# A change to a kernel

A Trainium2 kernel in Tile for eight cores. Each change is traced through the code before it is run; then its result is given, and at the end why.

## The inputs

From the reference program:

~~~python
D_MODEL = 1024
BATCH = 1
SEQ = 1024
DEPTH = 1
HEAD_DIM = 64
ATT_HEADS = 8
ATT_WIDTH = ATT_HEADS * HEAD_DIM
RWKV_HEADS = 8
RWKV_WIDTH = RWKV_HEADS * HEAD_DIM
MIX_WIDTH = ATT_WIDTH + RWKV_WIDTH
D_FF = 2816
N_DIRS = 2
DECAY_LORA = 64
ICLR_LORA = 64
GATE_LORA = 128
DILATED_PATTERNS = ((128, 1), (512, 4), (2048, 16))
ROPE_THETA = 10000.0
NORM_EPS = 1e-6
GN_EPS = 64e-5
ATT_IN = 3 * ATT_WIDTH
RWKV_IN = 3 * RWKV_WIDTH + N_DIRS * DECAY_LORA + N_DIRS * ICLR_LORA + GATE_LORA
IN_WIDTH = ATT_IN + RWKV_IN
kernel_name = "hymba_rwkv7_dilated_macaron_block"
_drawn_inputs = setup_float32
def setup_float32(seed: int = 0) -> dict:
    key = jax.random.key(0)
    keys = iter(jax.random.split(key, 40))
    def rnd(shape, scale):
        return scale * jax.random.normal(next(keys), (DEPTH,) + shape, jnp.float32)
    def gain(shape):
        return 1.0 + rnd(shape, 0.05)
    def unif(shape, lo, hi):
        return jax.random.uniform(next(keys), (DEPTH,) + shape, jnp.float32, lo, hi)
    x = jax.random.normal(next(keys), (BATCH, SEQ, D_MODEL), jnp.float32)
    return {
        "x": x,
        "ffn1_pre_g": gain((D_MODEL,)),
        "ffn1_w_gate": rnd((D_MODEL, D_FF), D_MODEL ** -0.5),
        "ffn1_w_up": rnd((D_MODEL, D_FF), D_MODEL ** -0.5),
        "ffn1_w_down": rnd((D_FF, D_MODEL), D_FF ** -0.5),
        "ffn1_post_g": gain((D_MODEL,)),
        "mix_pre_g": gain((D_MODEL,)),
        "w_in": rnd((D_MODEL, IN_WIDTH), D_MODEL ** -0.5),
        "rwkv_mu_prev": unif((RWKV_IN,), 0.0, 0.5),
        "rwkv_mu_next": unif((RWKV_IN,), 0.0, 0.5),
        "rwkv_w0": unif((N_DIRS, RWKV_WIDTH), -4.0, 1.0),
        "rwkv_w2": rnd((N_DIRS, DECAY_LORA, RWKV_WIDTH), 0.5 * DECAY_LORA ** -0.5),
        "rwkv_a0": rnd((N_DIRS, RWKV_WIDTH), 0.3),
        "rwkv_a2": rnd((N_DIRS, ICLR_LORA, RWKV_WIDTH), 0.5 * ICLR_LORA ** -0.5),
        "rwkv_g2": rnd((GATE_LORA, RWKV_WIDTH), GATE_LORA ** -0.5),
        "rwkv_k_k": 0.85 + rnd((RWKV_WIDTH,), 0.05),
        "rwkv_k_a": gain((RWKV_WIDTH,)),
        "rwkv_r_k": rnd((RWKV_HEADS, HEAD_DIM), 0.1),
        "rwkv_lnx_w": gain((RWKV_WIDTH,)),
        "rwkv_lnx_b": rnd((RWKV_WIDTH,), 0.02),
        "attn_out_g": gain((ATT_WIDTH,)),
        "w_out": rnd((MIX_WIDTH, D_MODEL), MIX_WIDTH ** -0.5),
        "mix_post_g": gain((D_MODEL,)),
        "ffn2_pre_g": gain((D_MODEL,)),
        "ffn2_w_gate": rnd((D_MODEL, D_FF), D_MODEL ** -0.5),
        "ffn2_w_up": rnd((D_MODEL, D_FF), D_MODEL ** -0.5),
        "ffn2_w_down": rnd((D_FF, D_MODEL), D_FF ** -0.5),
        "ffn2_post_g": gain((D_MODEL,)),
    }
def setup_float32(seed=0):
    import zlib
    import numpy as np
    out = dict(_drawn_inputs(seed))
    spreads = {}
    factors = {'rwkv_w2': 4.219,
     'rwkv_k_k': 123.809,
     'rwkv_k_a': 2.857,
     'rwkv_lnx_w': 3.8,
     'rwkv_lnx_b': 23.374,
     'ffn2_post_g': 3.939,
     'attn_out_g': 3.042,
     'rwkv_r_k': 4.221}
    for name, (base, spread) in spreads.items():
        noise = np.random.default_rng([zlib.crc32(name.encode()), seed]).standard_normal(out[name].shape)
        drawn = base * np.exp(spread * noise) if base else spread * noise
        out[name] = __import__('jax').numpy.asarray(drawn.astype(out[name].dtype))
    for name, factor in factors.items():
        out[name] = (out[name] * factor).astype(out[name].dtype)
    return out
def setup_inputs():
    return {k: jnp.asarray(v).astype(jnp.bfloat16) for k, v in setup_float32(0).items()}
~~~

## The kernel

This version passes the check below. Parts that the changes do not touch are left out, as marked.

~~~python
import math
import ml_dtypes
import numpy as np
import concourse.bass as bass
from concourse import mybir
from concourse.libnrt import PhysicalAddress, logical_to_physical_core_id
from concourse.replica_groups import get_dma_mask_from_physical
A = mybir.AluOpType
F = mybir.ActivationFunctionType
X = mybir.AxisListType.X
BF = mybir.dt.bfloat16
F32 = mybir.dt.float32
GRP = [list(range(8))]
D, FF, H, HD, S = 1024, 2816, 8, 64, 1024
ALL = ("core_a", "core_b", "hbm")
CW = math.exp(-0.5)
KAPPA = 1.194731830736173
def _route(arm, src, dst):
    base = arm.logical - arm.logical % 8
    ps, pd = (logical_to_physical_core_id(base + r) for r in (src, dst))
    pa = PhysicalAddress.from_phys(pd)
    return dict(pid=pa.pnc, routing_id=pa.rid, dma_engine_mask=get_dma_mask_from_physical(ps, pd))
def _engines(arm, src, dst):
    return _route(arm, src, dst)["dma_engine_mask"].bit_count()
# ... lines 25 to 42 left out
def _consts():
    p = np.arange(128)
    ident = np.eye(128)
# ... lines 46 to 65 left out
    bias = np.array([-1e30, 0.0, 6.625, 10.5])[cnt]
    parts = dict(ident=ident, sel_r=sel_r, sel_k=sel_k, i64=i64,
                 mm=np.concatenate([-lt, le], 1), mn=np.concatenate([lt, le], 1), mx=-gt,
                 u0=np.concatenate(us[0:2], 1), u1=np.concatenate(us[2:4], 1),
                 cos=cosqk, sin=sinqk, bias=bias)
    off, o = {}, 0
    for k, v in parts.items():
        off[k] = (o, o + v.shape[1])
        o += v.shape[1]
    md = np.zeros((8, 8, 128))
    for j in range(8):
        md[j, j, :] = -1.0
    return np.concatenate(list(parts.values()), 1).astype(ml_dtypes.bfloat16), off, md.reshape(8, 1024).astype(ml_dtypes.bfloat16)
def kernel(tc, ins, outs):
    nc = tc.nc
    PE, V, ACT, G, SP = nc.tensor, nc.vector, nc.scalar, nc.gpsimd, nc.sync
# ... lines 82 to 84 left out
    mdram = nc.inline_tensor(mdata, name="kmd")
    ncon = cdata.shape[1]
    EARLY = off['cos'][0]
    from contextlib import ExitStack
    with ExitStack() as top:
# ... lines 90 to 95 left out
        xs2 = wp1.tile([128, 2, D], BF, name="xs2")
        pid = SP.partition_id()
        par = pid % 2
        for j in range(2):
            o_ = par * 128 if j == 0 else 128 - par * 128
            SP.dma_start(out=xs2[:, j, :], in_=ins["x"][0][bass.ds(o_, 128), :])
        xs = xs2[:, 0, :]
        con = cp.tile([128, EARLY], BF, name="con")
        ACT.dma_start(out=con[:, 0:128], in_=cdram[:, 0:128])
        def C(k):
            a, b = off[k]
            return con[:, a:b] if b <= EARLY else con2[:, a - EARLY:b - EARLY]
        mhalf = cp.tile([128, 8], F32, name="mhalf")
        G.memset(mhalf[:], -0.5)
        def gcol(name, eng=SP):
            b = cp.tile([128, 8], BF, name=name + "_gb")
            eng.dma_start(out=b[:], in_=ins[name][0].rearrange("(k p) -> p k", p=128))
            return b
        def grow(name, n=D, pool=cp):
            t = pool.tile([128, n], BF, name=name + "_gr")
            SP.dma_start(out=t[:], in_=ins[name][0:1, :].broadcast_to([128, n]))
            return t
        gp1 = gcol("ffn1_pre_g", ACT)
        gp1f = cp.tile([128, 8], F32, name="gp1f")
        G.tensor_copy(gp1f[:], gp1[:])
        yall = cp.tile([128, 8, 128], BF, name="yall")
        SYNC = mybir.DependencyInfo(mybir.DependencyClass.Sync, mybir.DependencyReason.DATA)
        NOSYNC = mybir.DependencyInfo(mybir.DependencyClass.NoSync, mybir.DependencyReason.DATA)
        def after(d_, trig):
            tc.add_manual_dep(d_.ins, trig.ins.name, SYNC, reason="collective first")
        def gate(trig):
            g = sp.tile([1, 1], F32, name="gate_t", bufs=4)
            m = G.memset(g[:], 0.0)
            tc.add_manual_dep(m.ins, trig.ins.name, NOSYNC, reason="behind the send")
            return m
        def rstd_of(ss):
            v = sp.tile([128, 1], F32, name="rs_v", bufs=2)
            V.scalar_tensor_tensor(v[:], ss[:, 0:1], 1e-6, ss[:, 1:2], A.add, A.add)
            r = sp.tile([128, 1], F32, name="rs_r", bufs=2)
            G.tensor_tensor(r[:], v[:], mhalf[:, 0:1], A.pow)
            return r
        def warm(alloc, rhs, n):
            t = alloc()
            for _ in range(n):
                PE.matmul(t[:], C("ident"), rhs, start=True, stop=True)
        HH = [slice(0, 512), slice(512, 1024)]
        def sumsq(srcs):
            ss = sp.tile([128, 2], F32, name="ss", bufs=2)
            for i in range(2):
                junk = sp.tile([128, 512], BF, name="junk", bufs=2)
                ACT.activation(junk[:], srcs[i], F.Square, scale=1.0 / 32, accum_out=ss[:, i:i + 1])
            return ss
        def transpose_in(xn, gb, psum, tag):
            hT = []
            for i in range(2):
                pt = psum.tile([128, 4, 128], BF, name="ptr", tag=tag)
                for k in range(4):
                    PE.transpose(pt[:, k, :], xn[i][:, k * 128:(k + 1) * 128], C("ident"))
                t = sp.tile([128, 4, 128], BF, name=f"hT{i}")
                d_ = V.tensor_tensor(t[:], pt[:], gb[:, 4 * i:4 * i + 4].unsqueeze(2).broadcast_to([128, 4, 128]), A.mult)
                hT.append(t)
                evac = d_
            return (lambda k: hT[k // 4][:, k % 4, :]), evac
        def postnorm(pf, gq, src, scale, dst):
            pg, ss = [], sumsq([p[:] for p in pf])
            for i in range(2):
                t = sp.tile([128, 512], F32, name="pn_t", bufs=2)
                V.scalar_tensor_tensor(t[:], pf[i][:], scale, gq[:, HH[i]], A.mult, A.mult)
                pg.append(t)
            r = rstd_of(ss)
            for i in range(2):
                V.scalar_tensor_tensor(dst[i][:], pg[i][:], r[:], src[:, HH[i]], A.mult, A.add)
            def fin(keep, then):
                for i in range(2):
                    d_ = V.scalar_tensor_tensor(keep[:, HH[i]], pg[i][:], r[:], src[:, HH[i]], A.mult, A.add)
                    tc.add_manual_dep(d_.ins, then.ins.name, NOSYNC, reason="the projection first")
            return fin
        wi = wip.tile([128, 8, 3456], BF, name="wi")
        F1 = [(0, 2), (2, 3), (5, 3), (8, 3)]
        src_g = ins["ffn1_w_gate"][0].rearrange("(k p) n -> p k n", p=128)
        src_u = ins["ffn1_w_up"][0].rearrange("(k p) n -> p k n", p=128)
        src_d = ins["ffn1_w_down"][0].rearrange("(c p) n -> p c n", p=128)
        wgu = []
        for i, (f0, nf) in enumerate(F1):
            t = wp1.tile([128, 2, 8, nf * 128], BF, name=f"wgu{i}")
            wgu.append(t)
        wd1 = wp1.tile([128, 11, D], BF, name="wd1")
        win = ins["w_in"][0].rearrange("(k p) n -> p k n", p=128)
        prow = cp.tile([16, 128], BF, name="prow")
        G.memset(prow[:], 0.0)
        wbd = cp.tile([128, 2, 128], BF, name="wbd")
        G.memset(wbd[:], 0.0)
        w0r = cp.tile([1, 128], BF, name="w0r")
        g2s = cp.tile([128, 64], BF, name="g2s")
        lnw, lnb, ago = (cp.tile([128, 64], BF, name=n_) for n_ in ("lnw", "lnb", "ago"))
        gpm, gp2 = cp.tile([128, 8], BF, name="gpm"), cp.tile([128, 8], BF, name="gp2")
        gq1 = wp1.tile([128, D], BF, name="gq1")
        on128, on64 = cp.tile([128, 128], BF, name="on128"), cp.tile([64, 1], BF, name="on64")
        on1, onf = cp.tile([1, 128], BF, name="on1"), cp.tile([128, 128], F32, name="onf")
# ... lines 195 to 218 left out
        def load(o_, i_, n=2):
            d_ = SP.dma_start(out=o_, in_=i_)
            for _ in range(min(n, len(small))):
                a_, b_ = small.pop(0)
                SP.dma_start(out=a_, in_=b_)
            return d_
        def load_wi(a_, b_, g=None):
            d_ = load(wi[:, :, a_:b_], win[:, :, a_:b_], 3)
            if g is not None:
                after(d_, g)
# ... lines 229 to 239 left out
        fall = [wp1.tile([128, 512], BF, name=f"fall{i}") for i in range(2)]
        fmine = [wp1.tile([128, 512], BF, name=f"fmine{i}") for i in range(2)]
        h1 = sp.tile([128, D], F32, name="h1")
        with tc.psum_pool(name="f1a", bufs=1) as pfp, tc.psum_pool(name="f1b", bufs=3) as ps:
            hT2 = wp1.tile([128, 8, 2, 128], BF, name="hT2")
            for j in range(2):
                pt = ps.tile([128, 8, 128], BF, name="ptr", tag="gu")
# ... lines 247 to 255 left out
            rdf, rbc = wp1.tile([128, 2, 128], F32, name="rdf"), wp1.tile([128, 2, 128], F32, name="rbc")
            for j in range(2):
                ss = sp.tile([128, 1], F32, name="ss1", bufs=2)
                junk = wp1.tile([128, D], BF, name="junk1", bufs=2)
                ACT.activation(junk[:], xs2[:, j, :], F.Square, scale=1.0 / 32, accum_out=ss[:])
                V.tensor_scalar(ss[:], ss[:], 1e-6, None, A.add)
                r = sp.tile([128, 1], F32, name="rs_r", bufs=2)
                G.tensor_tensor(r[:], ss[:], mhalf[:, 0:1], A.pow)
                V.tensor_scalar(rdf[:, j], C("ident"), r[:], None, A.mult)
            aT = wp1.tile([128, 11, 256], BF, name="aT1")
            gus = []
            for i, (f0, nf) in enumerate(F1):
                for j in range(nf):
                    gu = ps.tile([128, 2, 256], F32, name="gu")
# ... lines 270 to 274 left out
                    if f0 + j == 1:
                        pr = pfp.tile([128, 256], F32, name="pr")
# ... lines 277 to 280 left out
                    for c, gu in gus:
                        gn = wp1.tile([128, 2, 256], F32, name="gn", bufs=2)
                        V.tensor_tensor(gn[:], gu[:], rbc[:].rearrange("p a b -> p (a b)").unsqueeze(1).broadcast_to([128, 2, 256]), A.mult)
                        sl = wp1.tile([128, 256], BF, name="sl", bufs=2)
# ... lines 285 to 287 left out
            pf2 = [[pfp.tile([128, 512], F32, name=f"pf{j}{i}") for i in range(2)] for j in range(2)]
            def down(j, hh, last=True):
                for c in range(11):
                    PE.matmul(pf2[j][hh][:], aT[:, c, 128 * j:128 * j + 128],
                              wd1[:, c, hh * 512:(hh + 1) * 512], start=(c == 0), stop=(c == 10 and last))
            with tc.collective(replica_groups=GRP, shared_outs=[f_[:] for f_ in fall], sems=2, stream="pair") as cc:
                for hh in range(2):
                    down(1, hh)
                    if hh == 0:
                        ACT.activation(fmine[hh][:], pf2[1][hh][:], F.Copy)
                    else:
                        V.tensor_copy(fmine[hh][:], pf2[1][hh][:])
                for arm in tc.SwitchCoreId([mybir.EngineType.Pool], n=128):
                    me = arm.logical % 8
                    for hh in range(2):
                        trig = cc.remote_dma(fall[hh][:], fmine[hh][:], remote_sem=cc.sems[hh], **_route(arm, me, me ^ 1))
                    for hh in range(2):
                        cc.wait_inc(cc.sems[hh], _engines(arm, me ^ 1, me), acquire=[fall[hh][:]])
                g1 = G.tensor_copy(sp.tile([1, 1], BF, name="gate_b")[:], fmine[1][0:1, 0:1])
            for hh in range(2):
                down(0, hh, False)
            for hh in range(2):
                PE.matmul(pf2[0][hh][:], C("ident"), fall[hh][:], start=False, stop=True)
            for o in (2048, 0, 512, 1024):
                load_wi(o, o + 512, g1)
            warm(lambda: ps.tile([128, 512], F32, name="wu", tag="gu"), fall[1][:], 15)
            pcp = ps.tile([128, 16], BF, name="pcp", tag="gu")
            PE.transpose(pcp[:], prow[:], con[0:16, 0:16])
            pcol, pcb, cen = cp.tile([128, 16], F32, name="pcol"), cp.tile([128, 16], BF, name="pcb"), cp.tile([128, 5], F32, name="cen")
            ACT.activation(pcol[:], pcp[:], F.Copy)
            ACT.activation(pcb[:], pcp[:], F.Copy)
            G.tensor_tensor(cen[:, 0:3], pcol[:, 0:3], pcol[:, 3:6], A.add)
            G.tensor_tensor(cen[:, 3:5], pcol[:, 6:10:2], pcol[:, 7:10:2], A.add)
            G.tensor_scalar(cen[:], cen[:], -1.0, 1.0, A.mult, A.add)
            a0c, kkc, kac = (pcol[:, i:i + 1] for i in range(10, 13))
            omka = cp.tile([128, 1], F32, name="omka")
            G.tensor_scalar(omka[:], kac, -1.0, 1.0, A.mult, A.add)
            dum = sp.tile([1, 1], F32, name="dum")
            hb = [sp.tile([128, 512], BF, name=f"hb{i}") for i in range(2)]
# ... lines 327 to 331 left out
        ex2 = ex2s.enter_context(tc.sbuf_pool(name="ex2", bufs=1, reuse_waits="tile"))
        con2 = ex.tile([128, ncon - EARLY], BF, name="con2")
        mdt = ex.tile([8, 1024], BF, name="mdt")
        everyR = ex2.tile([128, 8, 192], BF, name="everyR")
        everyA = ex.tile([128, 8, 196], BF, name="everyA")
        lall = ex2.tile([128, 8, 3, 130], BF, name="lall")
        mineR = wip.tile([128, 8, 192], BF, name="mineR")
        mineA = wip.tile([128, 8, 196], BF, name="mineA")
        lm = wip.tile([128, 3, 130], BF, name="lm")
        lt_ = wip.tile([128, 384], BF, name="lt_")
        G.memset(lm[:], 0.0)
        qT, kT = ex.tile([128, 1024], BF, name="qT"), ex.tile([128, 1024], BF, name="kT")
        for t in (qT, kT):
            G.memset(t[64:128, :], 0.0)
        G.memset(kT[64:72, :], 1.0)
        G.memset(mineA[:, :, 192:196], 1.0)
        HF = [slice(0, 64), slice(64, 128)]
        v3 = lambda ap: ap.rearrange("p (a b) -> p a b", b=128)
        c16 = lambda ap: ap.rearrange("p (c t) -> p c t", t=64)
        cs = lambda c: slice(64 * c, 64 * c + 64)
        hs = lambda h: slice(512 * h, 512 * h + 512)
        bc = lambda k, n: C(k).unsqueeze(1).broadcast_to([128, n, off[k][1] - off[k][0]])
        def E(name, shape=(128, 1024), dt=BF):
            pool = ex if name in ("dv", "zv", "sgd", "prod", "AR", "be", "ka", "DC") else ex2
            return pool.tile(list(shape), dt, name=name, tag=dict(tmp="th", kka="kx").get(name, name))
        with tc.psum_pool(name="zps", bufs=7) as zp, tc.psum_pool(name="zpt", bufs=1) as zpt:
            hT, evac = transpose_in(hb, gpm, zp, "zt")
            rz = rstd_of(sumsq([t[:] for t in hb]))
            ACT.activation(dum[:], rz[0:1, :], F.Sigmoid)
            keep(h1, evac)
            def zcols(o, n, behind=None):
                zt = zp.tile([128, 512], F32, name="zt")
                for k in range(8):
                    d_ = PE.matmul(zt[:, 0:n], hT(k), wi[:, k, o:o + n], start=(k == 0), stop=(k == 7))
                    if behind is not None and k == 0:
                        tc.add_manual_dep(d_.ins, behind.ins.name, NOSYNC, reason="lora first")
                return zt
            zt = zcols(3072, 384)
            ACT.activation(lt_[:], zt[:, 0:384], F.Copy, scale=rz[:])
            def zout(o, dst, on_act, behind=None):
                zt = zcols(o, 512, behind)
                z3 = zt[:].rearrange("p (c d) -> p c d", d=64)
                if on_act:
                    ACT.activation(dst, z3, F.Copy, scale=rz[:])
                else:
                    V.tensor_scalar(dst, z3, rz[:], None, A.mult)
            zout(1536, mineR[:, :, 0:64], False)
            zl = zpt.tile([128, 3, 128], BF, name="zl")
            for l in range(3):
                zt_i = PE.transpose(zl[:, l, :], lt_[:, 128 * l:128 * l + 128], C("ident"))
            for l in range(3):
                ACT.activation(lm[:, l, 1:129], zl[:, l, :], F.Copy, scale=cen[:, l:l + 1])
            for l in range(3):
                V.scalar_tensor_tensor(lm[:, l, 2:130], zl[:, l, :], pcol[:, l:l + 1], lm[:, l, 2:130], A.mult, A.add)
                V.scalar_tensor_tensor(lm[:, l, 0:128], zl[:, l, :], pcol[:, 3 + l:4 + l], lm[:, l, 0:128], A.mult, A.add)
            with tc.collective(replica_groups=GRP, shared_outs=[everyR[:], lall[:], everyA[:]], sems=3) as cc:
                r1, r2, r3 = cc.sems
                cc.remote_dma_broadcast_einops(lall[:].rearrange("p r l f -> p r (l f)"), lm[:].rearrange("p l f -> p (l f)"),
                                               remote_sem=r2, repeat="R p f -> S p R f")
                for j, o in ((2, 2560), (1, 2048)):
                    zout(o, mineR[:, :, 64 * j:64 * j + 64], True, zt_i)
                cc.remote_dma_broadcast_einops(everyR[:], mineR[:], remote_sem=r1, rearrange="R p S f -> S p R f")
                g1 = gate(cc.last_trigger)
                after(SP.dma_start(out=con2[:], in_=cdram[:, EARLY:]), g1)
                after(SP.dma_start(out=mdt[:], in_=mdram[:, :]), g1)
                dkr, dv = E("dkr", (128, 2, 3, 128)), E("dv", (64, 3, 64))
                for j, (rk, v_) in enumerate(((pcol[:, 6:7], pcol[0:64, 8:9]), (pcol[:, 7:8], pcol[0:64, 9:10]), (cen[:, 3:4], cen[0:64, 4:5]))):
                    V.tensor_scalar(dkr[:, 0, j], C("sel_k"), rk, None, A.mult)
                    V.tensor_scalar(dkr[:, 1, j], C("sel_r"), rk, None, A.mult)
                    V.tensor_scalar(dv[:, j], C("i64")[0:64], v_, None, A.mult)
                zout(0, mineA[:, :, 0:64], False)
                cc.wait_inc(r2, 16, acquire=[lall[:]])
                cc.wait_inc(r1, 16, acquire=[everyR[:]])
                ZU = lambda shape=(128, 512), dt=F32: zp.tile(list(shape), dt, name="zt")
                tc.no_sync_barrier()
                V.tensor_tensor(lall[:, 1:8, :, 1], lall[:, 1:8, :, 1], lall[:, 0:7, :, 129], A.add)
                V.tensor_tensor(lall[:, 0:7, :, 128], lall[:, 0:7, :, 128], lall[:, 1:8, :, 0], A.add)
                th, sgd = E("th"), E("sgd")
                ACT.activation(v3(th[:]), lall[:, :, 0, 1:129], F.Tanh)
                sgw = E("sgw", (128, 8, 128))
                for hh in range(2):
                    pl = ZU((128, 4, 128))
                    PE.matmul(pl[:], on1[:], w0r[:].unsqueeze(1).broadcast_to([1, 4, 128]), start=True, stop=False)
                    for i in range(4):
                        PE.matmul(pl[:, i, :], th[:, 512 * hh + 128 * i:512 * hh + 128 * i + 128], wbd[:, 0, :], start=False, stop=(i == 3))
                    ACT.activation(sgw[:, 4 * hh:4 * hh + 4, :], pl[:], F.Sigmoid)
                aa = E("aa")
                for hh in range(2):
                    pl = ZU()
                    PE.matmul(pl[:], wbd[:, 1, :], lall[:, 4 * hh:4 * hh + 4, 1, 1:129], start=True, stop=True)
                    ACT.activation(aa[:, hs(hh)], pl[:], F.Sigmoid, bias=a0c)
                ACT.activation(v3(sgd[:]), lall[:, :, 2, 1:129], F.Sigmoid)
                EI, Ei, EX = E("EI"), E("Ei"), E("EX")
                pd = []
                for q in range(4):
                    pl = ZU((128, 2, 2, 128))
                    for i in range(2):
                        for dd in range(2):
                            PE.matmul(pl[HF[dd], i].rearrange("p a b -> p (a b)"), sgw[:, 2 * q + i, HF[dd]], C("u%d" % dd), start=True, stop=True)
                    ACT.activation(v3(EX[:])[:, 2 * q:2 * q + 2], pl[:, :, 1], F.Exp, scale=-CW)
                    pd.append(pl)
                zout(512, mineA[:, :, 64:128], True)
                zrk, zv = E("zrk", (128, 1026)), E("zv", (64, 1026))
                for t in (zrk, zv):
                    G.memset(t[:, 0:1], 0.0)
                    G.memset(t[:, 1025:1026], 0.0)
                pt = ZU((128, 1024), BF)
                for i in range(8):
                    PE.transpose(pt[:, 128 * i:128 * i + 128], everyR[:, i, 0:128], C("ident"))
                V.tensor_copy(zrk[:, 1:1025], pt[:])
                pt = ZU((64, 1024), BF)
                for i in range(8):
                    PE.transpose(pt[:, 128 * i:128 * i + 128], everyR[:, i, 128:192], C("ident"))
                V.tensor_copy(zv[:, 1:1025], pt[:])
                TAPS = ((0, 0), (2, 1), (1, 2))
                K2, R2, sqk = E("K2"), E("R2"), E("sqk")
                for hh in range(2):
                    pk = ZU()
                    for i, j in TAPS:
                        PE.matmul(pk[:], dkr[:, 0, j], zrk[:, 512 * hh + (0, 2, 1)[j]:512 * hh + (0, 2, 1)[j] + 512], start=(j == 0), stop=(j == 2))
                    V.tensor_copy(K2[:, hs(hh)], pk[:])
                    ACT.activation(sqk[:, hs(hh)], pk[:], F.Square, scale=kkc)
                kx = E("kx")
                kxi = V.tensor_scalar(kx[:], K2[:], kkc, None, A.mult)
                for hh in range(2):
                    pk = ZU()
                    for i, j in TAPS:
                        PE.matmul(pk[:], dkr[:, 1, j], zrk[:, 512 * hh + (0, 2, 1)[j]:512 * hh + (0, 2, 1)[j] + 512], start=(j == 0), stop=(j == 2))
                    ACT.activation(R2[:, hs(hh)], pk[:], F.Copy)
                pss = ZU((128, 8))
                for i in range(8):
                    PE.matmul(pss[:, i:i + 1], sqk[0:64, 128 * i:128 * i + 128], on64[:], start=True, stop=True)
                ssm = E("ssm", (128, 8), F32)
                V.tensor_scalar(ssm[:], pss[:], 1e-24, None, A.max)
                for q, pl in enumerate(pd):
                    ACT.activation(v3(EI[:])[:, 2 * q:2 * q + 2], pl[:, :, 0], F.Exp, scale=-CW)
                    ACT.activation(v3(Ei[:])[:, 2 * q:2 * q + 2], pl[:, :, 0], F.Exp, scale=CW)
                DC = E("DC", (128, 16), F32)
                V.tensor_copy(DC[0:64], c16(EI[0:64])[:, :, 63])
                V.tensor_copy(DC[64:128], c16(EI[64:128])[:, :, 0])
                rdg = E("rdg", (128, 8, 128))
                rinv = []
                for hh in range(2):
                    q4 = slice(4 * hh, 4 * hh + 4)
                    G.tensor_tensor(ssm[:, q4], ssm[:, q4], mhalf[:, q4], A.pow)
                    V.tensor_tensor(rdg[:, q4], bc("ident", 4), ssm[:, q4].unsqueeze(2).broadcast_to([128, 4, 128]), A.mult)
                    pl = ZU()
                    PE.matmul(pl[:], on128[:], rdg[:, q4, :], start=True, stop=True)
                    rinv.append(pl)
                kk, kka, kd, tmp = E("kk"), E("kka"), E("kd"), E("tmp")
                AR = E("AR", (128, 16, 2, 64))
                be, ka = E("be"), E("ka")
                G.tensor_scalar(tmp[:], aa[:], kac, omka[:], A.mult, A.add)
                for hh in range(2):
                    V.tensor_tensor(kk[:, hs(hh)], kx[:, hs(hh)], rinv[hh][:], A.mult)
                V.tensor_tensor(kka[:], kk[:], aa[:], A.mult)
                V.tensor_tensor(AR[:, :, 0, :], c16(kk[:]), c16(EX[:]), A.mult)
                V.tensor_tensor(be[:], kka[:], Ei[:], A.mult)
                V.tensor_tensor(AR[:, :, 1, :], c16(R2[:]), c16(EI[:]), A.mult)
                V.tensor_tensor(kd[:], K2[:], tmp[:], A.mult)
                V.tensor_tensor(ka[:], kd[:], Ei[:], A.mult)
                prod = E("prod")
                G.tensor_tensor(prod[:], R2[:], kd[:], A.mult)
                zout(1024, mineA[:, :, 128:192], False)
                cc.remote_dma_broadcast_einops(everyA[:], mineA[:], remote_sem=r3, rearrange="R p S f -> S p R f")
                trig = gate(cc.last_trigger)
                cc.wait_inc(r3, 16, acquire=[everyA[:]])
        ex2s.close()
        wins.close()
        pre = top.enter_context(tc.sbuf_pool(name="pre", bufs=1, side="right", reuse_waits="tile"))
        G2 = [(0, 4), (4, 4), (8, 4), (12, 4), (16, 6)]
        s2g = ins["ffn2_w_gate"][0].rearrange("(k p) n -> p k n", p=128)
        s2u = ins["ffn2_w_up"][0].rearrange("(k p) n -> p k n", p=128)
        s2d = ins["ffn2_w_down"][0].rearrange("(c p) n -> p c n", p=128)
        gqm, gq2 = grow("mix_post_g", pool=pre), grow("ffn2_post_g", pool=pre)
        wo = pre.tile([128, 8, D], BF, name="wo_t")
        for s_ in range(2):
            d_ = SP.dma_start(out=wo[64 * s_:64 * s_ + 64], in_=ins["w_out"][0][512 * s_:512 * s_ + 512, :].rearrange(
                "(c d) n -> d c n", d=64))
            after(d_, trig)
        w2 = []
        def load_gu(i, pool, trig):
            f0, nf = G2[i]
            t = pool.tile([128, 2, 8, nf * 128], BF, name=f"w2gu{i}")
            for u, sr in enumerate((s2g, s2u)):
                after(SP.dma_start(out=t[:, u], in_=sr[:, :, f0 * 128:(f0 + nf) * 128]), trig)
            w2.append(t)
        NPRE = 3
        for i in range(NPRE):
            load_gu(i, pre, trig)
        with ExitStack() as mx:
# ... lines 523 to 526 left out
            TAG = dict(
                       lg="t2", osq="t1", WU="Nr", base="Xb", ysq="Kt", Ys="t3", oa="t3",  rdg="f", prod="f", aa="g",
                       X0="X", X1="X", X2="X", X3="X", X4="X", X5="X", Y1="Y", Y2="Y", Y3="Y", Y4="Y",
                       Rc="R", R1="R", R2i="R", R3="R", R4="R", R5="R")
            def B(name, shape=(128, 1024), dt=BF):
                t = TAG.get(name, name)
                return bp.tile(list(shape), dt, name=name, tag=t, bufs=2 if t in "XYR" else 1)
            def U(shape=(128, 512), dt=F32):
                return pu.tile(list(shape), dt, name="u", tag="u")
            def PA(shape=(128, 512), dt=F32):
                return pa.tile(list(shape), dt, name="pa", tag="pa")
            def mm(o, l, r, start=True, stop=True):
                PE.matmul(o, l, r, start=start, stop=stop)
            def each(fn, per, evac):
                nb = 512 // per
                for b in range(16 // nb):
                    pw = U((128, nb, per))
                    for c in range(nb):
                        for dd in range(2):
                            fn(pw[HF[dd], c, :], HF[dd], b * nb + c)
                    evac(pw, slice(b * nb, (b + 1) * nb))
            o_b = off["bias"][0] - EARLY
            junk2 = B("junk2", (128, 512))
            nm, nm2 = B("nm", (128, 8), F32), B("nm2", (128, 2, 8), F32)
            P = B("P", (128, 8, 1024))
# ... lines 552 to 568 left out
            def att_exp(n):
                for _ in range(min(n, len(exp_todo))):
                    kt, hh = exp_todo.pop(0)
                    sT = PA()
                    y0 = o_b + 896 - 128 * kt + 512 * hh
                    PE.matmul(sT[:], C("ident"), con2[:, y0:y0 + 512], start=True, stop=False)
                    PE.matmul(sT[:], kT[:, 128 * kt:128 * kt + 128], qT[:, hs(hh)], start=False, stop=True)
                    ACT.activation(P[:, kt, hs(hh)], sT[:], F.Exp, scale=0.125 / KAPPA)
# ... lines 577 to 584 left out
            def evn(pw, s_):
                ACT.activation(Nr[:, s_, :], pw[:], F.Copy)
                G.tensor_tensor(NT[:, s_, :], Nr[:, s_, :], bc("mn", 4), A.mult)
# ... lines 588 to 591 left out
            tc.add_manual_dep(t1i.ins, xi[-1].ins.name, NOSYNC, reason="rwkv first")
# ... lines 593 to 621 left out
            def tok(src, dst, dve):
                pw = U((128, 16, 64), BF)
                for c in range(16):
                    for dd in range(2):
                        PE.transpose(pw[HF[dd], c, :], src(HF[dd], c), C("i64")[HF[dd]])
                if dve:
                    V.tensor_copy(dst, pw[:])
                else:
                    ACT.activation(dst, pw[:], F.Copy)
# ... lines 631 to 699 left out
            WU = B("WU", (128, 16, 2, 64))
# ... lines 701 to 703 left out
            PT, Q = B("PT", (128, 16, 64)), B("Q", (128, 16, 64), F32)
            each(lambda o, p, c: mm(o, WU[p, c, 0, :], Bt[p, c, :]), 64,
                 lambda pw, s_: V.tensor_tensor(PT[:, s_, :], bc("i64", 8), pw[:], A.subtract))
            def qf(o, p, c):
                mm(o, Kt[p, c, :], Vt[p, c, :], True, False)
                mm(o, Bt[p, c, :], WU[p, c, 1, :], False, True)
            each(qf, 64, lambda pw, s_: V.tensor_tensor(Q[:, s_, :], pw[:], DC[:, s_].unsqueeze(2).broadcast_to([128, 8, 64]), A.mult))
            att_exp(2)
            GT = B("GT", (128, 16, 64))
# ... lines 713 to 717 left out
            Yp = [py.tile([128, 4, 64], F32, name=f"Yp{i}") for i in range(2)]
            def yout(c):
                j = c // 2
                pos = (0, j - 2) if 2 <= j < 6 else (1, j if j < 2 else j - 4)
                o = Yp[pos[0]][64 * (c % 2):64 * (c % 2) + 64, pos[1], :]
                mm(o, NT[:, c, 64:128], Vt[:, c, :], True, False)
                mm(o, MT[:, c, 64:128], WU[:, c, 1, :], False, False)
                mm(o, GT[:, c, :], Sa[:, c, :], False, True)
# ... lines 726 to 760 left out
            with tc.collective(replica_groups=GRP, shared_outs=[yall[:]], sems=1) as cc:
                (r1,) = cc.sems
                cc.remote_dma_broadcast_einops(yall[:], ymine[:], remote_sem=r1, rearrange="R p S f -> S p R f")
                trig = cc.last_trigger
                cc.wait_inc(r1, 16, acquire=[yall[:]])
        exs.close()
        with tc.sbuf_pool(name="wp2", bufs=1, reuse_waits="tile") as wp2:
            for i in range(NPRE, len(G2)):
                load_gu(i, wp2, trig)
            wd2 = wp2.tile([128, 22, D], BF, name="wd2")
# ... lines 771 to 773 left out
            h2 = sp.tile([128, D], F32, name="h2")
            with tc.psum_pool(name="ops", bufs=1) as op:
                yT = []
                for i in range(2):
                    pt = op.tile([128, 4, 128], BF, name=f"pty{i}")
                    for c in range(4):
                        PE.transpose(pt[:, c, :], yall[:, 4 * i + c, :], C("ident"))
                    t = sp.tile([128, 4, 128], BF, name=f"hT{i}")
# ... lines 782 to 786 left out
                po = [op.tile([128, 512], F32, name=f"po{i}") for i in range(2)]
# ... lines 788 to 790 left out
                hb = [sp.tile([128, 512], BF, name=f"hb{i}") for i in range(2)]
                keep = postnorm(po, gqm, h1, 1.0, hb)
            with tc.psum_pool(name="f2a", bufs=1) as pfp, tc.psum_pool(name="f2b", bufs=4) as ps:
# ... lines 794 to 797 left out
                rdf = wp2.tile([128, 128], F32, name="rdf")
                V.tensor_scalar(rdf[:], C("ident"), r[:], None, A.mult)
                rbc = wp2.tile([128, 128], F32, name="rbc")
                aT = wp2.tile([128, 22, 128], BF, name="aT2")
                for i, (f0, nf) in enumerate(G2):
                    for j in range(0, nf, 2):
                        gu = ps.tile([128, 2, 2, 128], F32, name="gu")
# ... lines 805 to 809 left out
                        if i + j == 0:
                            pr = ps.tile([128, 128], F32, name="pr", tag="gu")
                            PE.matmul(pr[:], onf[:], rdf[:], start=True, stop=True)
                            V.tensor_copy(rbc[:], pr[:])
                        gn = wp2.tile([128, 2, 2, 128], F32, name="gn", bufs=2)
                        V.tensor_tensor(gn[:], gu[:], rbc[:].unsqueeze(1).unsqueeze(1).broadcast_to([128, 2, 2, 128]), A.mult)
                        sl = wp2.tile([128, 2, 128], BF, name="sl2", bufs=2)
                        ACT.activation(sl[:], gn[:, 0], F.Silu)
                        G.tensor_tensor(aT[:, f0 + j:f0 + j + 2, :], sl[:], gn[:, 1], A.mult)
                pf = [pfp.tile([128, 512], F32, name=f"pf{i}") for i in range(2)]
# ... lines 820 to 822 left out
                ob = [sp.tile([128, 512], BF, name=f"hb{i}") for i in range(2)]
                postnorm(pf, gq2, h2, 0.5, ob)
        with tc.sbuf_pool(name="fin", bufs=1) as fp:
            oall = [fp.tile([128, 8, 512], BF, name=f"oall{i}") for i in range(2)]
            with tc.collective(replica_groups=GRP, shared_outs=[o[:] for o in oall], sems=2) as cc:
                for arm in tc.SwitchCoreId([mybir.EngineType.Pool, mybir.EngineType.SP], n=128):
# ... lines 829 to 831 left out
                    if me == 0:
                        for i in range(2):
                            cc.wait_inc(cc.sems[i], sum(_engines(arm, r, 0) for r in range(8)), acquire=[oall[i][:]])
                        for i in range(2):
                            SP.dma_start(out=out[0].rearrange("(r p) n -> p r n", p=128)[:, :, hs(i)], in_=oall[i][:])
~~~

## The check

Each version is built for the chip and then run in the instruction-level simulator with its race detector on. The run must end, and the outputs must be finite and agree with the reference within bounds. A version can fail by a data race, a semaphore race, a deadlock, NaN or inf, wrong values, a read of memory that it has not written, or a refusal by the build. The simulator fills memory that was never written with NaN and refuses most reads of bytes that still belong to an earlier tile. Tile gives a tile its slot at its first write; tiles of one tag take their slots in the order in which the code first writes them, while other ready work may be reordered; a deadlock over slots is found when the kernel is built.

## Change 1, to the kernel above

~~~diff
--- before.py
+++ after.py
@@ -119,6 +119,18 @@
         gp1f = cp.tile([128, 8], F32, name="gp1f")
         G.tensor_copy(gp1f[:], gp1[:])
         yall = cp.tile([128, 8, 128], BF, name="yall")
+        class Ordered:
+            def __init__(self, eng):
+                self.eng, self.last = eng, None
+            def __getattr__(self, name):
+                fn = getattr(self.eng, name)
+                def call(*a, **k):
+                    d_ = fn(*a, **k)
+                    if self.last is not None:
+                        tc.add_manual_dep(d_.ins, self.last.ins.name, NOSYNC, reason="in order")
+                    self.last = d_
+                    return d_
+                return call
         SYNC = mybir.DependencyInfo(mybir.DependencyClass.Sync, mybir.DependencyReason.DATA)
         NOSYNC = mybir.DependencyInfo(mybir.DependencyClass.NoSync, mybir.DependencyReason.DATA)
         def after(d_, trig):
@@ -341,9 +353,6 @@
         lt_ = wip.tile([128, 384], BF, name="lt_")
         G.memset(lm[:], 0.0)
         qT, kT = ex.tile([128, 1024], BF, name="qT"), ex.tile([128, 1024], BF, name="kT")
-        for t in (qT, kT):
-            G.memset(t[64:128, :], 0.0)
-        G.memset(kT[64:72, :], 1.0)
         G.memset(mineA[:, :, 192:196], 1.0)
         HF = [slice(0, 64), slice(64, 128)]
         v3 = lambda ap: ap.rearrange("p (a b) -> p a b", b=128)
@@ -354,6 +363,7 @@
         def E(name, shape=(128, 1024), dt=BF):
             pool = ex if name in ("dv", "zv", "sgd", "prod", "AR", "be", "ka", "DC") else ex2
             return pool.tile(list(shape), dt, name=name, tag=dict(tmp="th", kka="kx").get(name, name))
+        oPE, oV, oACT, oG = (Ordered(e_) for e_ in (nc.tensor, nc.vector, nc.scalar, nc.gpsimd))
         with tc.psum_pool(name="zps", bufs=7) as zp, tc.psum_pool(name="zpt", bufs=1) as zpt:
             hT, evac = transpose_in(hb, gpm, zp, "zt")
             rz = rstd_of(sumsq([t[:] for t in hb]))
@@ -404,24 +414,63 @@
                 cc.wait_inc(r1, 16, acquire=[everyR[:]])
                 ZU = lambda shape=(128, 512), dt=F32: zp.tile(list(shape), dt, name="zt")
                 tc.no_sync_barrier()
+                PE, V, ACT, G = oPE, oV, oACT, oG
                 V.tensor_tensor(lall[:, 1:8, :, 1], lall[:, 1:8, :, 1], lall[:, 0:7, :, 129], A.add)
                 V.tensor_tensor(lall[:, 0:7, :, 128], lall[:, 0:7, :, 128], lall[:, 1:8, :, 0], A.add)
-                th, sgd = E("th"), E("sgd")
+                th, sgd, sgw, aa = E("th"), E("sgd"), E("sgw", (128, 8, 128)), E("aa")
+                zrk, zv = E("zrk", (128, 1026)), E("zv", (64, 1026))
+                for t in (zrk, zv):
+                    G.memset(t[:, 0:1], 0.0)
+                    G.memset(t[:, 1025:1026], 0.0)
+                pls = []
                 ACT.activation(v3(th[:]), lall[:, :, 0, 1:129], F.Tanh)
-                sgw = E("sgw", (128, 8, 128))
+                for hh in range(2):
+                    pl = ZU()
+                    PE.matmul(pl[:], wbd[:, 1, :], lall[:, 4 * hh:4 * hh + 4, 1, 1:129], start=True, stop=True)
+                    pls.append(pl)
+                ACT.activation(aa[:, hs(0)], pls[0][:], F.Sigmoid, bias=a0c)
                 for hh in range(2):
                     pl = ZU((128, 4, 128))
                     PE.matmul(pl[:], on1[:], w0r[:].unsqueeze(1).broadcast_to([1, 4, 128]), start=True, stop=False)
                     for i in range(4):
                         PE.matmul(pl[:, i, :], th[:, 512 * hh + 128 * i:512 * hh + 128 * i + 128], wbd[:, 0, :], start=False, stop=(i == 3))
                     ACT.activation(sgw[:, 4 * hh:4 * hh + 4, :], pl[:], F.Sigmoid)
-                aa = E("aa")
-                for hh in range(2):
-                    pl = ZU()
-                    PE.matmul(pl[:], wbd[:, 1, :], lall[:, 4 * hh:4 * hh + 4, 1, 1:129], start=True, stop=True)
-                    ACT.activation(aa[:, hs(hh)], pl[:], F.Sigmoid, bias=a0c)
+                ACT.activation(aa[:, hs(1)], pls[1][:], F.Sigmoid, bias=a0c)
                 ACT.activation(v3(sgd[:]), lall[:, :, 2, 1:129], F.Sigmoid)
+                pt = ZU((128, 1024), BF)
+                for i in range(8):
+                    PE.transpose(pt[:, 128 * i:128 * i + 128], everyR[:, i, 0:128], C("ident"))
+                V.tensor_copy(zrk[:, 1:1025], pt[:])
+                pt = ZU((64, 1024), BF)
+                for i in range(8):
+                    PE.transpose(pt[:, 128 * i:128 * i + 128], everyR[:, i, 128:192], C("ident"))
+                K2, R2, sqk, kx = E("K2"), E("R2"), E("sqk"), E("kx")
+                def taps(u, hh):
+                    pk = ZU()
+                    for i, j in ((0, 0), (2, 1), (1, 2)):
+                        a_ = 512 * hh + (0, 2, 1)[j]
+                        PE.matmul(pk[:], dkr[:, u, j], zrk[:, a_:a_ + 512], start=(j == 0), stop=(j == 2))
+                    return pk
                 EI, Ei, EX = E("EI"), E("Ei"), E("EX")
+                kk, kka, kd, tmp = E("kk"), E("kka"), E("kd"), E("tmp")
+                AR = E("AR", (128, 16, 2, 64))
+                be, ka, prod = E("be"), E("ka"), E("prod")
+                pks = [taps(0, hh) for hh in range(2)]
+                for hh in range(2):
+                    ACT.activation(sqk[:, hs(hh)], pks[hh][:], F.Square, scale=kkc)
+                    V.tensor_copy(K2[:, hs(hh)], pks[hh][:])
+                G.tensor_scalar(tmp[:], aa[:], kac, omka[:], A.mult, A.add)
+                V.tensor_scalar(kx[:], K2[:], kkc, None, A.mult)
+                V.tensor_copy(zv[:, 1:1025], pt[:])
+                pss = ZU((128, 8))
+                for i in range(8):
+                    PE.matmul(pss[:, i:i + 1], sqk[0:64, 128 * i:128 * i + 128], on64[:], start=True, stop=True)
+                ssm, rdg = E("ssm", (128, 8), F32), E("rdg", (128, 8, 128))
+                V.tensor_scalar(ssm[:], pss[:], 1e-24, None, A.max)
+                for hh in range(2):
+                    q4 = slice(4 * hh, 4 * hh + 4)
+                    G.tensor_tensor(ssm[:, q4], ssm[:, q4], mhalf[:, q4], A.pow)
+                V.tensor_tensor(kd[:], K2[:], tmp[:], A.mult)
                 pd = []
                 for q in range(4):
                     pl = ZU((128, 2, 2, 128))
@@ -430,71 +479,40 @@
                             PE.matmul(pl[HF[dd], i].rearrange("p a b -> p (a b)"), sgw[:, 2 * q + i, HF[dd]], C("u%d" % dd), start=True, stop=True)
                     ACT.activation(v3(EX[:])[:, 2 * q:2 * q + 2], pl[:, :, 1], F.Exp, scale=-CW)
                     pd.append(pl)
-                zout(512, mineA[:, :, 64:128], True)
-                zrk, zv = E("zrk", (128, 1026)), E("zv", (64, 1026))
-                for t in (zrk, zv):
-                    G.memset(t[:, 0:1], 0.0)
-                    G.memset(t[:, 1025:1026], 0.0)
-                pt = ZU((128, 1024), BF)
-                for i in range(8):
-                    PE.transpose(pt[:, 128 * i:128 * i + 128], everyR[:, i, 0:128], C("ident"))
-                V.tensor_copy(zrk[:, 1:1025], pt[:])
-                pt = ZU((64, 1024), BF)
-                for i in range(8):
-                    PE.transpose(pt[:, 128 * i:128 * i + 128], everyR[:, i, 128:192], C("ident"))
-                V.tensor_copy(zv[:, 1:1025], pt[:])
-                TAPS = ((0, 0), (2, 1), (1, 2))
-                K2, R2, sqk = E("K2"), E("R2"), E("sqk")
-                for hh in range(2):
-                    pk = ZU()
-                    for i, j in TAPS:
-                        PE.matmul(pk[:], dkr[:, 0, j], zrk[:, 512 * hh + (0, 2, 1)[j]:512 * hh + (0, 2, 1)[j] + 512], start=(j == 0), stop=(j == 2))
-                    V.tensor_copy(K2[:, hs(hh)], pk[:])
-                    ACT.activation(sqk[:, hs(hh)], pk[:], F.Square, scale=kkc)
-                kx = E("kx")
-                kxi = V.tensor_scalar(kx[:], K2[:], kkc, None, A.mult)
-                for hh in range(2):
-                    pk = ZU()
-                    for i, j in TAPS:
-                        PE.matmul(pk[:], dkr[:, 1, j], zrk[:, 512 * hh + (0, 2, 1)[j]:512 * hh + (0, 2, 1)[j] + 512], start=(j == 0), stop=(j == 2))
-                    ACT.activation(R2[:, hs(hh)], pk[:], F.Copy)
-                pss = ZU((128, 8))
-                for i in range(8):
-                    PE.matmul(pss[:, i:i + 1], sqk[0:64, 128 * i:128 * i + 128], on64[:], start=True, stop=True)
-                ssm = E("ssm", (128, 8), F32)
-                V.tensor_scalar(ssm[:], pss[:], 1e-24, None, A.max)
+                for hh in range(2):
+                    pk = taps(1, hh)
+                    V.tensor_copy(R2[:, hs(hh)], pk[:])
                 for q, pl in enumerate(pd):
                     ACT.activation(v3(EI[:])[:, 2 * q:2 * q + 2], pl[:, :, 0], F.Exp, scale=-CW)
                     ACT.activation(v3(Ei[:])[:, 2 * q:2 * q + 2], pl[:, :, 0], F.Exp, scale=CW)
-                DC = E("DC", (128, 16), F32)
-                V.tensor_copy(DC[0:64], c16(EI[0:64])[:, :, 63])
-                V.tensor_copy(DC[64:128], c16(EI[64:128])[:, :, 0])
-                rdg = E("rdg", (128, 8, 128))
                 rinv = []
                 for hh in range(2):
                     q4 = slice(4 * hh, 4 * hh + 4)
-                    G.tensor_tensor(ssm[:, q4], ssm[:, q4], mhalf[:, q4], A.pow)
                     V.tensor_tensor(rdg[:, q4], bc("ident", 4), ssm[:, q4].unsqueeze(2).broadcast_to([128, 4, 128]), A.mult)
                     pl = ZU()
                     PE.matmul(pl[:], on128[:], rdg[:, q4, :], start=True, stop=True)
                     rinv.append(pl)
-                kk, kka, kd, tmp = E("kk"), E("kka"), E("kd"), E("tmp")
-                AR = E("AR", (128, 16, 2, 64))
-                be, ka = E("be"), E("ka")
-                G.tensor_scalar(tmp[:], aa[:], kac, omka[:], A.mult, A.add)
-                for hh in range(2):
-                    V.tensor_tensor(kk[:, hs(hh)], kx[:, hs(hh)], rinv[hh][:], A.mult)
-                V.tensor_tensor(kka[:], kk[:], aa[:], A.mult)
-                V.tensor_tensor(AR[:, :, 0, :], c16(kk[:]), c16(EX[:]), A.mult)
-                V.tensor_tensor(be[:], kka[:], Ei[:], A.mult)
-                V.tensor_tensor(AR[:, :, 1, :], c16(R2[:]), c16(EI[:]), A.mult)
-                V.tensor_tensor(kd[:], K2[:], tmp[:], A.mult)
+                zout(512, mineA[:, :, 64:128], True)
+                DC = E("DC", (128, 16), F32)
+                c8 = [slice(0, 8), slice(8, 16)]
+                for hh in range(2):
+                    h_, c_ = hs(hh), c8[hh]
+                    V.tensor_tensor(kk[:, h_], kx[:, h_], rinv[hh][:], A.mult)
+                    V.tensor_tensor(kka[:, h_], kk[:, h_], aa[:, h_], A.mult)
+                    V.tensor_tensor(AR[:, c_, 0, :], c16(kk[:])[:, c_], c16(EX[:])[:, c_], A.mult)
+                    V.tensor_tensor(be[:, h_], kka[:, h_], Ei[:, h_], A.mult)
+                    V.tensor_tensor(AR[:, c_, 1, :], c16(R2[:])[:, c_], c16(EI[:])[:, c_], A.mult)
+                zout(1024, mineA[:, :, 128:192], True)
                 V.tensor_tensor(ka[:], kd[:], Ei[:], A.mult)
-                prod = E("prod")
+                V.tensor_copy(DC[0:64], c16(EI[0:64])[:, :, 63])
+                V.tensor_copy(DC[64:128], c16(EI[64:128])[:, :, 0])
+                cc.remote_dma_broadcast_einops(everyA[:], mineA[:], remote_sem=r3, rearrange="R p S f -> S p R f")
+                for t in (qT, kT):
+                    G.memset(t[64:128, :], 0.0)
+                G.memset(kT[64:72, :], 1.0)
                 G.tensor_tensor(prod[:], R2[:], kd[:], A.mult)
-                zout(1024, mineA[:, :, 128:192], False)
-                cc.remote_dma_broadcast_einops(everyA[:], mineA[:], remote_sem=r3, rearrange="R p S f -> S p R f")
                 trig = gate(cc.last_trigger)
+                PE, V, ACT, G = nc.tensor, nc.vector, nc.scalar, nc.gpsimd
                 cc.wait_inc(r3, 16, acquire=[everyA[:]])
         ex2s.close()
         wins.close()
~~~

### Trace

1. The diff, hunk by hunk.
 - Class `Ordered` wraps an engine. Each call adds a NOSYNC edge from the new instruction to the previous one issued through the same wrapper.
 - The memsets of `qT` and `kT` (rows 64:128, then `kT[64:72]`) leave the start of the phase and return after the everyA broadcast.
 - `oPE, oV, oACT, oG` are made.
 - After `tc.no_sync_barrier()` the names PE, V, ACT, G are rebound to the wrappers. The LoRA part is rearranged: zrk/zv edge memsets early, `aa` matmuls first, transposes of everyR early, `taps`, ssm, tmp and kd early, `pd` later. PSUM tag "zt" (7 buffers) is used in a new order, and so are ex2/ex tags, including the shared tags "th" and "kx".
 - The tail: R2 copies go to V, `zout(512)` moves after rinv, the kka/AR/be products are split into halves, `zout(1024)` evacuates on ACT, DC moves later, and the names are restored after `gate`.

2. The wrapper. `self.last = d_` is set after the edge is added, so each instruction depends on its predecessor in code order. `zcols`, `zout` and `gate` are closures over kernel's own variables, so rebinding reaches them: the calls `zout(512)`, `zout(1024)` and `gate` become ordered too. The collective's own Pool instructions do not pass through `oG`. On V the consequence is strict: no V instruction issued through `oV` may move ahead of an earlier one. The scheduler has lost its freedom inside this block.

3. qT/kT memsets. Who writes rows 64:128 before the attention reads `kT[:, 128 * kt:...]` at all 128 partitions? The moved memsets come before the `with ExitStack() as mx` part in code, and the one-fill of `kT[64:72, :]` still follows the zero fill. Between the old and new places no printed line touches qT or kT. Tile tracks the write-then-write and write-then-read orders; closed by the line order. The further writers (att_max) are in left-out lines.

4. PSUM slots in tag "zt", under strict order. Do more than seven live tiles ever block a first write? Sequence after `zout(0)`: pls0, pls1, two sgw tiles, pt (zrk), pt (zv), pk0, pk1, pss, pd0..pd3, two R2 tiles, rinv0, rinv1, zt(512), zt(1024).
 - At pk0, the eighth in this list with pls0 as first is pk1. Its slot needs one of the seven tiles before it, such as pls0, to be released. pls0 is read by `ACT.activation(aa[:, hs(0)]...)`, which sits right behind Tanh on ACT and waits for nothing later. No block.
 - pt (zv) is held until `V.tensor_copy(zv...)`, which follows the two K2 copies and kx. Those need pk0 and pk1, which PE writes before pss. Live then: pt, pk0, pk1 and pss, at most 4.
 - pd0..pd3 are held until the EI/Ei exponentials. The two R2 tiles make 6 live. rinv0 needs a seventh at most, and the R2 copies on V precede the rdg products. No block.
 - rinv0, rinv1 and zt(512) are 3 after pd is drained. ACT's order is EI/Ei then the zout(512) copy, which agrees with PE's order.
 The PSUM count closes at 6 or 7.

5. Tag "th" in ex2: `tag=dict(tmp="th", kka="kx").get(name, name)`, pool `bufs=1`. tmp can take the slot only when th is released. th is read by the sgw matmuls on PE, all earlier in code, and they depend on Tanh and PE's earlier work only. tmp is written by `G.tensor_scalar(tmp[:], aa[:], ...)`, whose G predecessors are the zrk/zv memsets. aa's two halves are written on ACT before sgd. No instruction that reads th comes after tmp's write; closed.

6. Tag "kx" in ex2, one slot for kx and kka. kx is written once by `V.tensor_scalar(kx[:], K2[:], kkc, ...)`. Its readers are `V.tensor_tensor(kk[:, h_], kx[:, h_], rinv[hh][:], A.mult)` for hh = 0 and hh = 1. kka is first written inside the same loop. By hand:
 - hh = 0: `h_` = 0:512. kk[:, 0:512] reads kx[:, 0:512]. Then kka[:, 0:512] is written: this is kka's first write, so Tile must give it the one slot of tag "kx".
 - That slot belongs to kx until its release, which depends on every accessor of kx.
 - hh = 1: kk[:, 512:1024] reads kx[:, 512:1024]. This is an accessor of kx, and it is later in code.
 Before the change both kk halves were issued, then one whole kka product, so kx's last reader preceded kka's first write. That order is gone.

7. Could the scheduler rescue it by running kk of hh = 1 first? That read needs kx, rinv[1] and kk only, so without edges it would be ready. With `oV`, the chain is kk(0) → kka(0) → AR(0) → be(0) → AR(1 index, half 0) → kk(1). kk(1) has a NOSYNC path from kka(0). kka(0) waits on kx's release, and kx's release waits on kk(1). The cycle is kka(0) → release of kx → kk(1) → kka(0). It depends on no timing.

8. Could kka be in another pool or have a second buffer? The list for `ex` is "dv", "zv", "sgd", "prod", "AR", "be", "ka", "DC"; kx and kka are absent, so both are in ex2, opened with `bufs=1`. `pool.tile` in `E` passes no bufs of its own. The tag map is context in the diff, not altered. The cycle stands.

9. Remaining places. mineA: columns 0:64, 64:128 and 128:192 come from three zouts and 192:196 from the memset, all before the broadcast in code. `zout(1024)` on ACT reads PSUM and writes SBUF, legal. R2's copy on V from PSUM is legal. taps: j runs 0, 1, 2 with start at 0 and stop at 2, offsets 0, 2, 1, as before. DC reads EI after all its writes. ssm's pow on G reads SBUF only. `kxi` is no longer assigned; no printed line uses it, and left-out lines cannot be judged. The gate memset carries an edge to the trigger and to prod, both earlier, and nothing that these two wait for depends on it, so it adds no cycle.

10. Weighing. Data values and PSUM use close. The slot cycle in tag "kx" is certain on every schedule, because the V edges fix the order and the tag has one slot; it is met while the kernel is being built, before any simulation. The forecast is a deadlock over slots, found by the build.

Verdict before the run: it deadlocks (chance of passing: 3 in 100).

### Result

The version deadlocked.

~~~text
concourse.bass_interp.DeadlockException: Deadlock detected!
Tile kka_1302 (needed by I-1399, InstTensorTensor from kernel.py::128) is waiting for a slot of tag 'kx' of pool 'ex2' (bufs=1); all of that tag's slots are held by kx_1297.
If the tiles on a line above must be live at the same time, raise bufs= for their tag or give some of them another tag.
Core 0, ins I-1400, InstTensorTensor from kernel.py::128 deadlocked waiting for instruction I-1399, InstTensorTensor from kernel.py::128 to start in instruction I-1400
Core 0, ins I-1401, InstTensorTensor from kernel.py::128 deadlocked waiting for instruction I-1399, InstTensorTensor from kernel.py::128 to complete in instruction I-1401
Core 0, ins I-1406, InstTensorTensor from concourse/kernels
~~~

## Trying a fix

Steps 6 and 7 found this: `kka_1302` wants the one slot of tag `kx` in `ex2`, held by `kx_1297`; I-1399 is the first half of `kka`. Both `kk` halves must precede it, as before the change; a separate tag would cost SBUF. The printed message is cut.

~~~diff
--- before.py
+++ after.py
@@ -497,6 +497,7 @@
                 c8 = [slice(0, 8), slice(8, 16)]
                 for hh in range(2):
+                    V.tensor_tensor(kk[:, hs(hh)], kx[:, hs(hh)], rinv[hh][:], A.mult)
+                for hh in range(2):
                     h_, c_ = hs(hh), c8[hh]
-                    V.tensor_tensor(kk[:, h_], kx[:, h_], rinv[hh][:], A.mult)
                     V.tensor_tensor(kka[:, h_], kk[:, h_], aa[:, h_], A.mult)
                     V.tensor_tensor(AR[:, c_, 0, :], c16(kk[:])[:, c_], c16(EX[:])[:, c_], A.mult)
~~~

Both readers of `kx` now precede the first write of `kka` in the `oV` chain, so the slot is released without a cycle. The second `kk` half needs only `rinv[1]`, whose `rdg` product already stands before the loop. No tile or byte is added, and tag `zt` still needs at most seven slots. A second fault in the reordered block or in its left-out dependents remains possible, but the printed orders agree. Chance of passing: 87 in 100.

The patched version passed the check.

The pass confirms that the slot cycle is gone. It does not prove each reordered line alone, and the patched version was not run on a chip. The patch cures the fault. It gives up a possible overlap: through `oV`, `kka` of half 0 now also waits for `rinv[1]`. A tag of its own for `kka`, in `E`, is another place to mend. The forecast's "needs only `rinv[1]`" is false, as that half also reads `kx`.

## Why change 1 failed

The rule comes from the code and from how Tile gives out slots: pool `ex2` has `bufs=1`, and `E` puts `kka` under the tag of `kx`. The new tile can have the slot only when every access to the old one is over. Before the change, the single whole-tile `kka` product read both halves of `kk`, so both reads of `kx` had to come before it. After the change, the first half of `kka` needs only the first half of `kk`, and the `oV` chain puts the second `kk` half, the last reader of `kx`, behind a write that waits for that reader.

On a chip. The build stops while the instructions are being ordered, so no program exists and nothing reaches a chip.

The trace in hindsight. The forecast was right. Steps 6 to 8 decided it: step 6 finds the shared slot with a later reader, step 7 the `oV` chain that forbids running that reader first, step 8 that no second buffer or other pool is involved. The message confirms the tag, the pool, `bufs=1` and both tiles. The pass of the patched version bears out, for the simulator, what steps 3, 4, 5 and 9 closed: the moved qT/kT memsets, the seven "zt" buffers, the "th" tag, and the unassigned `kxi`. Steps 3 and 9 rested partly on left-out lines and said so. Whether the halves would build without the `Ordered` chain was not run.

To carry over. When a product over whole tiles is split into halves, check the tiles that share a tag: where the new tile must take the slot of an old one, as always with `bufs=1`, every access to the old tile must be able to come before the new tile's first write. Where an added dependency chain fixes an engine's order, the scheduler cannot move such an access ahead.
